# A change to a kernel

A Trainium2 kernel in raw Bass. Each change is traced through the code before it is run; then its result is given, and at the end why.

## The inputs

From the reference program:

~~~python
D_MODEL = 1024
BATCH = 1
SEQ = 2048
DEPTH = 1
DEC_BATCH = 8
DEC_SEQ = 8
PAST_LEN = 16384
PAGE_SIZE = 128
N_MIXERS = 2
SSM_WIDTH = D_MODEL // 2
SSM_GROUP = 16
SSM_GROUPS = SSM_WIDTH // SSM_GROUP
SSM_STATE = 64
SGU_WIDTH = D_MODEL
SGU_HEADS = 8
SGU_HEAD_DIM = SGU_WIDTH // SGU_HEADS
CHUNK = 128
N_EXPERT_GROUPS = 4
EXPERTS_PER_GROUP = 4
N_EXPERTS = N_EXPERT_GROUPS * EXPERTS_PER_GROUP
TOP_K = 2
D_EXPERT = D_MODEL // 4
EPS = 1e-6
kernel_name = "hybrid_s5_sgu_hmoe_step"
_drawn_inputs = setup_inputs
def setup_inputs(seed: int = 0) -> dict:
    key = jax.random.key(seed)
    ks = jax.random.split(key, 32)
    f32 = jnp.float32
    n = jnp.arange(SSM_STATE, dtype=f32)
    return {
        "x_prompt": _normal(ks[0], (BATCH, SEQ, D_MODEL), 1.0),
        "x_sample": _normal(ks[1], (DEC_BATCH, DEC_SEQ, D_MODEL), 1.0),
        "state_ssm_re": _normal(ks[2], (DEC_BATCH, SSM_GROUPS, SSM_STATE), 0.1),
        "state_ssm_im": _normal(ks[3], (DEC_BATCH, SSM_GROUPS, SSM_STATE), 0.1),
        "norm_mix": 1.0 + _normal(ks[4], (DEPTH, D_MODEL), 0.05),
        "norm_ffn": 1.0 + _normal(ks[5], (DEPTH, D_MODEL), 0.05),
        "norm_final": 1.0 + _normal(ks[6], (D_MODEL,), 0.05),
        "ssm_w_in": _normal(ks[7], (D_MODEL, SSM_WIDTH), D_MODEL ** -0.5),
        "ssm_lambda_re": -0.5 + _normal(ks[8], (SSM_GROUPS, SSM_STATE), 0.01),
        "ssm_lambda_im": math.pi * n[None, :] + _normal(ks[9], (SSM_GROUPS, SSM_STATE), 0.01),
        "ssm_log_step": jax.random.uniform(ks[10], (SSM_GROUPS,), f32, math.log(1e-3), math.log(1e-1)),
        "ssm_b_re": _normal(ks[11], (SSM_GROUPS, SSM_STATE, SSM_GROUP), (2 * SSM_GROUP) ** -0.5),
        "ssm_b_im": _normal(ks[12], (SSM_GROUPS, SSM_STATE, SSM_GROUP), (2 * SSM_GROUP) ** -0.5),
        "ssm_c_re": _normal(ks[13], (SSM_GROUPS, SSM_GROUP, SSM_STATE), (2 * SSM_STATE) ** -0.5),
        "ssm_c_im": _normal(ks[14], (SSM_GROUPS, SSM_GROUP, SSM_STATE), (2 * SSM_STATE) ** -0.5),
        "ssm_d": 1.0 + _normal(ks[15], (SSM_GROUPS, SSM_GROUP), 0.1),
        "ssm_w_out": _normal(ks[16], (SSM_WIDTH, 2 * D_MODEL), SSM_WIDTH ** -0.5),
        "sgu_w_in": _normal(ks[17], (D_MODEL, 2 * SGU_WIDTH), D_MODEL ** -0.5),
        "sgu_norm_g": 1.0 + _normal(ks[18], (SGU_WIDTH,), 0.05),
        "sgu_norm_b": _normal(ks[19], (SGU_WIDTH,), 0.02),
        "sgu_w_s": _normal(ks[20], (SGU_HEADS, CHUNK, CHUNK), CHUNK ** -0.5),
        "sgu_b_s": 1.0 + _normal(ks[21], (SGU_HEADS, CHUNK), 0.1),
        "sgu_w_out": _normal(ks[22], (SGU_WIDTH, D_MODEL), SGU_WIDTH ** -0.5),
        "moe_router_group": _normal(ks[23], (DEPTH, D_MODEL, N_EXPERT_GROUPS), D_MODEL ** -0.5),
        "moe_router_expert": _normal(ks[24], (DEPTH, D_MODEL, N_EXPERTS), D_MODEL ** -0.5),
        "moe_w_gate": _normal(ks[25], (DEPTH, N_EXPERTS, D_MODEL, D_EXPERT), D_MODEL ** -0.5),
        "moe_w_up": _normal(ks[26], (DEPTH, N_EXPERTS, D_MODEL, D_EXPERT), D_MODEL ** -0.5),
        "moe_w_down": _normal(ks[27], (DEPTH, N_EXPERTS, D_EXPERT, D_MODEL), D_EXPERT ** -0.5),
    }
def setup_inputs(seed=0):
    import zlib
    import numpy as np
    out = dict(_drawn_inputs(seed))
    spreads = {}
    factors = {}
    for name, (base, spread) in spreads.items():
        noise = np.random.default_rng([zlib.crc32(name.encode()), seed]).standard_normal(out[name].shape)
        drawn = base * np.exp(spread * noise) if base else spread * noise
        out[name] = jnp.asarray(drawn.astype(out[name].dtype))
    for name, factor in factors.items():
        out[name] = (out[name] * factor).astype(out[name].dtype)
    return out
~~~

## The kernel

This version passes the check below. Parts that the changes do not touch are left out, as marked.

~~~python
from contextlib import ExitStack
import concourse.bass as bass
from concourse import mybir
F32 = mybir.dt.float32
I32 = mybir.dt.int32
U32 = mybir.dt.uint32
F32R = mybir.dt.float32r
ALU = mybir.AluOpType
ACT = mybir.ActivationFunctionType
AX = mybir.AxisListType.X
ds = bass.ds
P = 128
D = 1024
SEQ, DECB, DECS = 2048, 8, 8
L = 8
NCH = DECB + SEQ // L
NP_CH = SEQ // L
NT = NCH * L
KD = D // P
W = 512
G, GC, ST = 32, 16, 64
PR = G // 2
CB = W // P
TT = -(-NT // P)
TF = NT // P
LAST = NT - TF * P
NG, NEG, NE = 4, 4, 16
DE = 256
SLOTS = (2 * NT + NE * (P - 1)) // P
EPS = 1e-6
INV_2PI = 0.15915494309189535
ROUND = 12582912.0
PI_HI, PI_MID, PI_LO = 6.28125, 0.0019350051879882812, 3.0199159819e-07
PI_IN = 3.1415925
RSQRT_SEED = 1597463007.0
EW = KD * 2 * DE + (DE // P) * D
CUTS, UP_CUTS = 3, 2
CW = EW // CUTS
FULL = 2 * NT // P
C_EXP, C_AT, C_NEXT, C_USED = (i * SLOTS for i in range(4))
SKIP = 1
NF = 4
def hybrid_kernel(nc, x_rows, x_cols, s0, par, b_in, c_in, d_in, gmix, gffn, gfin, w_in, w_out, w_route,
                  w_gu, w_dn, y_out, st_out):
    uD = nc.dram_tensor("u_by_step", (L, P, CB, NCH), F32, kind="Internal").ap()
    yD = nc.dram_tensor("y_by_block", (CB, P, 8, NCH), F32, kind="Internal").ap()
    x2D = nc.dram_tensor("x_sums", (NT + P, D), F32, kind="Internal").ap()
    xnD = nc.dram_tensor("x_normed", (NT, D), F32, kind="Internal").ap()
    outer = ExitStack()
    with outer:
        scope = [outer]
        def sb(name, shape, dt=F32):
            return scope[0].enter_context(nc.sbuf_tensor(name, shape, dt))
        def sem(name):
            return outer.enter_context(nc.semaphore(name))
        def cut(ap, n):
            return ap[0:n]
        pbig = outer.enter_context(nc.psum_tensor("pbig", [P, 8, 512], F32))
        ident = sb("ident", [P, P])
        ones = sb("ones", [P, P])
        upper = sb("upper", [P, P])
# ... lines 62 to 72 left out
        U = sb("U", [P, G, NCH])
        FO = sb("FO", [P, 2, PR, DECB + 1])
        mix = ExitStack()
        scope[0] = mix
        PAR = sb("PAR", [P, 3, PR])
        s0_sb = sb("s0_sb", [P, 2, PR, DECB])
        BC = sb("BC", [P, 4, PR, GC])
        d_sb = sb("d_sb", [P, G])
        gm_sb = sb("gm_sb", [P, KD])
        sm = sb("sm", [P, 10, PR])
        PW = sb("PW", [P, 3, L + 1, PR])
        PH = sb("PH", [P, 2, 8, PR])
        tq = sb("tq", [P, 2, PR * 4])
        BB = sb("BB", [P, 2, PR, GC])
        WT = sb("WT", [P, 2, PR, NP_CH])
        E = sb("E", [P, 2, PR, L * GC])
        CL = sb("CL", [P, 2, PR, (L + 1) * GC])
        T = sb("T", [P, G, L * GC])
# ... lines 91 to 96 left out
        AN = uT[1][:, :, :].rearrange("p b k -> p (b k)")[:, 0:5 * 9 * PR].rearrange("p (f l r) -> p f l r", f=5, l=9)
# ... lines 98 to 101 left out
        Kp = [sb(f"Kp{b}", [GC, 8, L * GC]) for b in range(2)]
        kd = sb("kd", [GC, 8, GC])
# ... lines 104 to 106 left out
        ES = [sb(f"ES{b}", [P, 2, P]) for b in range(2)]
        MZ = [sb(f"MZ{b}", [P, 2, 2, P]) for b in range(2)]
        NS = [sb(f"NS{b}", [P, 2, P]) for b in range(2)]
# ... lines 110 to 112 left out
        TS = [sb(f"TS{b}", [P, 2, P]) for b in range(2)]
# ... lines 114 to 137 left out
        WR = sb("WR", [P, 2 * EW])
        WH = sb("WH", [P, 2 * EW], F32R)
        WL = sb("WL", [P, 2 * EW], F32R)
# ... lines 141 to 147 left out
        EE = sb("EE", [P, TT, NG, NEG])
# ... lines 149 to 182 left out
        scope[0] = est
        fx = [sb(f"fx{b}", [P, D]) for b in range(NF)]
        fo = [sb(f"fo{b}", [P, D]) for b in range(NF)]
        fss = sb("fss", [P, NF])
        fnv = sb("fnv", [P, 2, NF])
        fj = sb("fj", [P, D])
        est.close()
        names = """par_in win_in con_in c_g1 c_pool dch w_scaled act_small pws_ready pool_chain cl_ready tabs_ready
            x_in0 x_in1 sq_done red_done ss_done var_done std_done um_done u_evac u_stored u_in
            k_done k_evac t_in t_zero tr_done mz_done v_done v_used es_done cp_done z_done scan_done turned_on sp_done k_full y_done gelu_done fo_done
            y_stored y_in dchb mz_zero st_stored
            wout_in w2_hi w2_lo ys_done ys_hi ys_lo a_done sig_done x2_done xn_done xr_in0 xr_in1 x2_st0 x2_st1 xn_st0 xn_st1 xt_done xt_evac rl_done rl_evac ssq_done dchc
            dchd dche exp_d cnt_done one_hot_done tbl_done ctl_done d_iota d_ready exp_in
            gat0 gat1 xgt_done xgt_evac xgt_lo gu_done h_done sl_done ht_done ht_evac hi_split lo_split dn_done dn_evac wts
acc_done spare_set f_in0 f_in1 f_in2 f_in3 f_sq f_out f_st0 f_st1 f_st2 f_st3 dchf f_std""".split()
        S = {n: sem(n) for n in names}
        block = outer.enter_context(nc.Block())
        def steps(eng, n, step):
            step(0, 0)
            step(1, 1)
            with eng.Fori(1, n // 2) as i:
                step(2 * i, 0)
                step(2 * i + 1, 1)
        def early(t, n=2):
            return isinstance(t, int) and t < n
        def used(eng, t):
            return eng.value_load(ctrl[0:1, ds(C_AT + t, 1)], min_val=0, max_val=EW) != SKIP
        class Chain:
            def __init__(self, eng, s):
                self.eng, self.s, self.n = eng, s, 0
            def __call__(self, ins):
                self.n += 1
                ins.then_inc(self.s, 1)
                self.eng.wait_ge(self.s, self.n)
        @block.sync
        def _(sp):
            for dst_, src in ((PAR[:, :, :], par), (s0_sb[:, :, :, :], s0), (BC[:, :, :, :], b_in),
                              (d_sb[:, :], d_in), (gm_sb[:, :], gmix)):
                sp.dma_start(dst_, src).then_inc(S["par_in"], 16)
            sp.dma_start(w1[:, :, :], w_in).then_inc(S["win_in"], 16)
            for j in range(2):
                sp.dma_start(xT[j][:, :, :], x_cols[j]).then_inc(S[f"x_in{j}"], 16)
            sp.dma_start(gf_b[:, :], gffn.partition_broadcast(P)).then_inc(S["con_in"], 16)
            sp.dma_start(gl_b[:, :], gfin.partition_broadcast(P)).then_inc(S["con_in"], 16)
            sp.dma_start(wr_sb[:, :, :], w_route).then_inc(S["con_in"], 16)
            for j in range(L):
                sp.wait_ge(S["u_evac"], CB * (j + 1))
                if j + 2 < L:
                    sp.wait_ge(S["sq_done"], j + 1)
                    sp.dma_start(xT[j % 2][:, :, :], x_cols[j + 2]).then_inc(S[f"x_in{j % 2}"], 16)
                sp.dma_start(uD[j], uT[j % 2][:, :, :]).then_inc(S["u_stored"], 16)
                sp.wait_ge(S["u_stored"], 16 * (j + 1))
                for cb in range(CB):
                    sp.dma_start(U[j * GC:(j + 1) * GC, cb * 8:(cb + 1) * 8, :],
                                 uD[j].rearrange("(g c) b k -> b c g k", c=GC)[cb]).then_inc(S["u_in"], 16)
                if j >= L - 4:
                    n = j - (L - 4)
                    sp.wait_ge(S["k_full"], n + 1)
                    sp.wait_ge(S["t_zero"], 1)
                    for i in range(L):
                        sp.dma_start(T[i * GC:(i + 1) * GC, n * 8:(n + 1) * 8, i * GC:L * GC],
                                     Kp[n % 2][:, :, 0:(L - i) * GC]).then_inc(S["t_in"], 16)
            sp.wait_ge(S["um_done"], CB * L)
            sp.wait_ge(S["tabs_ready"], 1)
            sp.wait_ge(S["t_in"], 16 * L * 4)
            sp.dma_start(w2[:, :, :], w_out).then_inc(S["wout_in"], 16)
            for cb in range(CB):
                sp.wait_ge(S["gelu_done"], 8 * (cb + 1))
                sp.dma_start(yD[cb], U[:, cb * 8:(cb + 1) * 8, :]).then_inc(S["y_stored"], 16)
                if cb == CB - 1:
                    sp.wait_ge(S["fo_done"], 2 * PR)
                    sp.wait_ge(S["y_done"], G)
                sp.wait_ge(S["y_stored"], 16 * (cb + 1))
                for g in range(8):
# ... lines 257 to 259 left out
            def c_load(t, b, rows=P):
                if not early(t):
                    sp.wait_ge(S["x2_done"], t - 1)
                sp.dma_start(cut(xr[b], rows)[:, :], x_rows[ds(t * P, rows), :]).then_inc(S[f"xr_in{b}"], 16)
            def c_store(t, b, rows=P):
                sp.wait_ge(S["x2_done"], t + 1)
                sp.dma_start(x2D[ds(t * P, rows), :], cut(x2[b], rows)[:, :]).then_inc(S[f"x2_st{b}"], 16)
                sp.wait_ge(S["xn_done"], t + 1)
                sp.dma_start(xnD[ds(t * P, rows), :], cut(xn[b], rows)[:, :]).then_inc(S[f"xn_st{b}"], 16)
# ... lines 269 to 293 left out
            def f_load(t, b, rows=P):
                sp.dma_start(cut(fx[b], rows)[:, :], x2D[ds(t * P, rows), :]).then_inc(S[f"f_in{b}"], 16)
            def f_store(t, b, rows=P):
                sp.wait_ge(S["f_out"], t + 1)
                sp.dma_start(y_out[ds(t * P, rows), :], cut(fo[b], rows)[:, :]).then_inc(S[f"f_st{b}"], 16)
# ... lines 299 to 314 left out
        def _(pool):
# ... lines 316 to 322 left out
            ch(pool.affine_select(out=upper[:, :], in_=upper[:, :], compare_op=ALU.is_gt, fill=0.0, base=0,
                                  pattern=[[1, P]], channel_multiplier=-1))
            pool.memset(T[:, :, :], 0.0).then_inc(S["t_zero"], 1)
            pool.wait_ge(S["pws_ready"], 1)
            def cmul(ore, oim, are, aim, bre, bim, ta, tb):
                ch(pool.tensor_tensor(ta, are, bre, ALU.mult))
                ch(pool.tensor_tensor(ore, aim, bim, ALU.mult))
                ch(pool.tensor_tensor(ore, ta, ore, ALU.subtract))
                ch(pool.tensor_tensor(ta, are, bim, ALU.mult))
                ch(pool.tensor_tensor(oim, aim, bre, ALU.mult))
                ch(pool.tensor_tensor(oim, ta, oim, ALU.add))
            m, hp = L + 1, PR // 2
            def v4(ap):
                return ap.rearrange("p r (d c) -> p r d c", c=GC)
            def over_c(ap, h):
                return ap[:, :, h].rearrange("p d r -> p r d").unsqueeze(3).to_broadcast([P, hp, m, GC])
            def over_d(ap, h):
                return ap[:, h, :].unsqueeze(2).to_broadcast([P, hp, m, GC])
            for h in (slice(0, hp), slice(hp, PR)):
                cre, cim = over_d(BC[:, 2, :, :], h), over_d(BC[:, 3, :, :], h)
# ... lines 343 to 353 left out
            for j in range(L):
                bre, bim = BB[:, 0, :, :], BB[:, 1, :, :]
                pre = PW[:, 0, L - 1 - j, :].unsqueeze(2).to_broadcast([P, PR, GC])
                pim = PW[:, 1, L - 1 - j, :].unsqueeze(2).to_broadcast([P, PR, GC])
                tj = p1[:, 0:PR * GC].rearrange("p (r c) -> p r c", c=GC)
                cmul(E[:, 0, :, j * GC:(j + 1) * GC], E[:, 1, :, j * GC:(j + 1) * GC], bre, bim, pre, pim, tj, None)
            ch(pool.memset(WT[:, 0, :, 0:1], 1.0))
            ch(pool.memset(WT[:, 1, :, 0:1], 0.0))
            for l in range(8):
                n = 1 << l
                for h in ((slice(0, PR),) if n < NP_CH // 2 else (slice(0, hp), slice(hp, PR))):
                    m = h.stop - h.start
                    pre = PH[:, 0, l, h].unsqueeze(2).to_broadcast([P, m, n])
                    pim = PH[:, 1, l, h].unsqueeze(2).to_broadcast([P, m, n])
                    tl = p1[:, 0:m * n].rearrange("p (r k) -> p r k", k=n)
                    cmul(WT[:, 0, h, n:2 * n], WT[:, 1, h, n:2 * n], WT[:, 0, h, 0:n], WT[:, 1, h, 0:n], pre, pim, tl, None)
            pre = PW[:, 0, L, :].unsqueeze(2).to_broadcast([P, PR, DECB])
            pim = PW[:, 1, L, :].unsqueeze(2).to_broadcast([P, PR, DECB])
            cmul(F0[:, 0, :, :], F0[:, 1, :, :], s0_sb[:, 0, :, :], s0_sb[:, 1, :, :], pre, pim,
                 p1[:, 0:PR * DECB].rearrange("p (r k) -> p r k", k=DECB), None)
            pool.memset(p1[:, 0:1], 0.0).then_inc(S["tabs_ready"], 1)
            pool.wait_ge(S["um_done"], CB * (L - 1))
            pool.wait_ge(S["sq_done"], L - 1)
            for b in range(2):
                pool.memset(MZ[b][:, :, :, :], 0.0).then_inc(S["mz_zero"], 1)
            pool.wait_ge(S["um_done"], CB * L)
            pool.wait_ge(S["u_evac"], CB * L)
            pool.wait_ge(S["u_stored"], 16 * L)
            for b in range(2):
                pool.memset(Sp[b][:, :, DECB:DECB + 1], 0.0).then_inc(S["mz_zero"], 1)
            pool.wait_ge(S["t_in"], 16 * L * 4)
            def b_copy(r, b):
                if not early(r):
                    pool.wait_ge(S["y_done"], 2 * r - 2)
                pool.tensor_copy(NS[b][:, :, :], CL[:, :, ds(r, 1), GC:(L + 1) * GC].rearrange("p a o k -> p a (o k)")).then_inc(S["cp_done"], 1)
                pool.tensor_copy(TS[b][:, :, :], T[:, ds(2 * r, 2), :]).then_inc(S["cp_done"], 1)
                pool.tensor_copy(Sp[b][:, :, 0:DECB], s0_sb[:, :, ds(r, 1), :].rearrange("p a o k -> p a (o k)")).then_inc(S["cp_done"], 1)
            def b_states(r, b):
                pool.wait_ge(S["turned_on"], 2 * r + 2)
                pool.tensor_tensor(Sp[b][:, 0, DECB + 1:NCH + 1], z[b][:, 0, :], r2[b][:, 1, :], ALU.subtract).then_inc(S["sp_done"], 1)
                pool.tensor_tensor(Sp[b][:, 1, DECB + 1:NCH + 1], z[b][:, 1, :], r2[b][:, 0, :], ALU.add).then_inc(S["sp_done"], 1)
                pool.wait_ge(S["sp_done"], 2 * r + 2)
                pool.tensor_copy(FO[:, :, ds(r, 1), DECB:DECB + 1].rearrange("p a o k -> p a (o k)"), Sp[b][:, :, NCH:NCH + 1]).then_inc(S["fo_done"], 2)
            for b in range(2):
                b_copy(b, b)
            for b in range(2):
                b_states(b, b)
            with pool.Fori(1, PR // 2) as i:
                for b in range(2):
                    b_copy(2 * i + b, b)
                for b in range(2):
                    b_states(2 * i + b, b)
            pool.wait_ge(S["y_in"], 16 * CB * 8)
            yflat = U[:, :, :].rearrange("p (b i) k -> p b (i k)", b=CB)
            def c_copy(t, b, rows=P):
                if not early(t):
                    pool.wait_ge(S["ys_lo"], t - 1)
                pool.tensor_copy(ys[b][:, :, 0:rows], yflat[:, :, ds(t * P, rows)]).then_inc(S["ys_done"], 1)
# ... lines 412 to 428 left out
            def gather(t):
                if t >= 2:
                    pool.wait_ge(S["xgt_done"], 2 * t - 2)
                pool.indirect_dma_start(xg[t % 2][:, :], None, xnD,
                                        bass.IndirectOffsetOnAxis(ap=token_of[:, t:t + 1], axis=0)).then_inc(S[f"gat{t % 2}"], 16)
            def scatter(t):
                pool.wait_ge(S["dn_evac"], t + 1)
                if t >= 1:
                    pool.wait_ge(S["acc_done"], 16 * t)
                pool.indirect_dma_start(x2D, bass.IndirectOffsetOnAxis(ap=sum_of[:, t:t + 1], axis=0), yo[t % 2][:, :], None,
                                        compute_op=ALU.add).then_inc(S["acc_done"], 16)
            def if_used(transfer, t):
                if t < FULL:
                    transfer(t)
                else:
                    with pool.If(used(pool, t)):
                        transfer(t)
# ... lines 446 to 452 left out
        def _(act):
# ... lines 454 to 461 left out
            def a_step(j, b):
                i = j // 2 if isinstance(j, int) else None
                act.wait_ge(S[f"x_in{b}"], 8 * (j - b) + 16)
                if not (isinstance(j, int) and j == 0):
                    act.wait_ge(S["red_done"], j)
                act.activation(sq[:, :, :], xT[b][:, :, :], ACT.Square).then_inc(S["sq_done"], 1)
                act.wait_ge(S["var_done"], j + 1)
                act.activation(rst[b][:, :], rst[b][:, :], ACT.Sqrt).then_inc(S["std_done"], 1)
            def k_out(n):
                act.wait_ge(S["k_done"], n + 1)
                if n >= 2:
                    act.wait_ge(S["t_in"], 16 * L * (n - 1))
                for h in range(2):
                    act.activation(Kp[n % 2][:, :, :].rearrange("c (r h) k -> c r h k", h=2)[:, :, h, :],
                                   pbig[0:GC, 6 + h, :].rearrange("p (g k) -> p g k", g=4), ACT.Copy).then_inc(S["k_evac"], 1)
            for j in range(L):
                a_step(j, j % 2)
                if j >= L - 4:
                    k_out(j - (L - 4))
            act.wait_ge(S["mz_zero"], 2)
            act.wait_ge(S["tabs_ready"], 1)
            def b_es(r, b):
                act.activation(ES[b][:, :, :], E[:, :, ds(r, 1), :].rearrange("p a o k -> p a (o k)"), ACT.Copy).then_inc(S["es_done"], 1)
            def b_mz(r, b, more=True):
                act.wait_ge(S["tr_done"], r + 1)
                if not early(r):
                    act.wait_ge(S["v_done"], r - 1)
                tr = pbig[:, 4 + 3 * b, 0:2 * P].rearrange("p (a m) -> p a m", a=2)
                act.activation(MZ[b][:, 0, :, 0:ST], tr[:, :, 0:ST], ACT.Copy).then_inc(S["mz_done"], 1)
                act.activation(MZ[b][:, 1, :, ST:P], tr[:, :, ST:P], ACT.Copy).then_inc(S["mz_done"], 1)
                if more:
                    b_es(r + 2, b)
            def b_gelu(r):
                for g in range(2):
                    act.wait_ge(S["y_done"], 2 * r + g + 1)
                    act.activation(U[:, ds(2 * r + g, 1), :].rearrange("p o k -> p (o k)"), pbig[:, 5 + g, 0:NCH],
                                   ACT.Gelu_apprx_tanh).then_inc(S["gelu_done"], 1)
            b_es(0, 0)
            b_es(1, 1)
            for r in range(6):
                b_mz(r, r % 2)
            b_gelu(0)
            b_gelu(1)
            with act.Fori(1, PR // 2 - 3) as i:
                for b in range(2):
                    b_mz(2 * i + (b + 4), b)
                for b in range(2):
                    b_gelu(2 * i + b)
            b_mz(PR - 2, 0, more=False)
# ... lines 511 to 513 left out
            act.wait_ge(S["wout_in"], 16)
            act.wait_ge(S["gelu_done"], G)
            act.wait_ge(S["fo_done"], 2 * PR)
            for n in (2, 3, 0, 1):
                c = slice(n * 512, (n + 1) * 512)
                act.activation(w2H[:, :, c], w2[:, :, c], ACT.Copy).then_inc(S["w2_hi"], 1)
            def c_y_hi(t, b, rows=P):
                act.wait_ge(S["ys_done"], t + 1)
                if not early(t):
                    act.wait_ge(S["a_done"], 4 * t - 4)
                act.activation(ysH[b][:, :, 0:rows], ys[b][:, :, 0:rows], ACT.Copy).then_inc(S["ys_hi"], 1)
            def c_gate(t, b, rows=P):
                if not early(t, 1):
                    act.wait_ge(S["x2_done"], t)
                for n in range(2):
                    act.wait_ge(S["a_done"], 4 * t + 3 + n)
                    act.activation(sg[0:rows, n * 512:(n + 1) * 512], pbig[0:rows, 2 + n, :], ACT.Sigmoid).then_inc(S["sig_done"], 1)
                act.wait_ge(S["x2_done"], t + 1)
                act.activation(junk[0:rows, :], x2[b][0:rows, :], ACT.Square, accum_out=ssq[0:rows, ds(t, 1)]).then_inc(S["ssq_done"], 1)
            def c_turned(t, rows=P):
                for n in range(2):
                    act.wait_ge(S["xt_done"], 2 * t + n + 1)
                    if n == 0 and not early(t, 1):
                        act.wait_ge(S["rl_done"], t)
                    act.activation(xnT[:, 4 * n:4 * n + 4, 0:rows],
                                   pbig[:, 4 + n, :].rearrange("p (a m) -> p a m", a=4)[:, :, 0:rows], ACT.Copy).then_inc(S["xt_evac"], 1)
            def c_routed(t, rows=P):
                act.wait_ge(S["rl_done"], t + 1)
                act.activation(logit[0:rows, ds(t, 1), :].rearrange("p o k -> p (o k)"), pbig[0:rows, 6, 0:20], ACT.Copy).then_inc(S["rl_evac"], 1)
# ... lines 543 to 579 left out
            def e_x(s, b):
                if not early(s):
                    act.wait_ge(S["gu_done"], s - 1)
                for n in range(2):
                    act.wait_ge(S["xgt_done"], 2 * s + n + 1)
                    act.activation(xgH[b][:, 4 * n:4 * n + 4, :], pbig[:, 4 + n, :].rearrange("p (a m) -> p a m", a=4), ACT.Copy).then_inc(S["xgt_evac"], 1)
            def e_silu(s, b):
                act.wait_ge(S["gu_done"], s + 1)
                if not early(s, 1):
                    act.wait_ge(S["h_done"], s)
                act.activation(sl[:, :], pbig[:, 6, 0:DE], ACT.Silu).then_inc(S["sl_done"], 1)
            def e_y(s, b, maybe=False):
                if maybe:
                    with act.If(used(act, s)):
                        e_y_out(s, b)
                    with act.Else():
                        act.wait_ge(S["dn_done"], s + 2)
                        act.wait_ge(S["dn_evac"], s)
                        act.nop().then_inc(S["dn_evac"], 1)
                else:
                    e_y_out(s, b)
            def e_y_out(s, b):
                act.wait_ge(S["dn_done"], s + 2)
                if not early(s):
                    act.wait_ge(S["acc_done"], 16 * s - 16)
                act.wait_ge(S["ctl_done"], 1)
                act.activation(yo[b][:, :].rearrange("p (a m) -> p a m", a=2), pbig[:, 0:2, :], ACT.Copy,
                               scale=cw_of[:, ds(s, 1)]).then_inc(S["dn_evac"], 1)
            def e_word(s):
                return act.value_load(ctrl[0:1, ds(C_NEXT + s, 1)], min_val=0, max_val=EW)
            def e_split(s, to, part):
                with act.If(to != SKIP):
                    if part == 0:
                        e = act.value_load(ctrl[0:1, ds(C_EXP + s, 1)], min_val=0, max_val=NE - 1)
                        act.wait_ge(S["wts"], e * 32 + 64)
                    if not early(s, 1):
                        act.wait_ge(S["dn_done"] if part else S["gu_done"], s + part)
                    act.wait_ge(S["ctl_done"], 1)
                    for c in (range(UP_CUTS), range(UP_CUTS, CUTS))[part]:
                        act.activation(WH[:, ds(to + c * CW, CW)], WR[:, ds(to + c * CW, CW)], ACT.Copy).then_inc(S["hi_split"], 1)
# ... lines 620 to 636 left out
            def four(i, maybe):
                to = e_word(4 * i + 2)
                for n in range(2, 6):
                    to = e_act(4 * i + n, n % 2, to, ahead=n < 5, maybe=maybe)
# ... lines 641 to 649 left out
            def f_norm(t, b, rows=P):
                act.wait_ge(S[f"f_in{b}"], 16 * (t // NF) + 16 if isinstance(t, int) else 4 * (t - b) + 16)
                act.activation(fj[0:rows, :], fx[b][0:rows, :], ACT.Square, accum_out=fss[0:rows, b:b + 1]).then_inc(S["f_sq"], 1)
                act.wait_ge(S["f_sq"], t + 1)
                if not early(t, NF):
                    act.wait_ge(S["f_out"], t - NF + 1)
                act.activation(fnv[0:rows, 0, b:b + 1], fss[0:rows, b:b + 1], ACT.Sqrt, scale=1.0 / D,
                               bias=epsc[0:rows, 0:1]).then_inc(S["f_std"], 1)
# ... lines 658 to 664 left out
        def _(pe):
            def k_groups(n):
                pe.wait_ge(S["cl_ready"], 1)
                if n >= 1:
                    pe.wait_ge(S["k_evac"], 2 * n)
                for h in range(2):
                    for q in range(4):
                        r = 4 * n + q
                        for a in range(2):
                            mm = pe.matmul(pbig[0:GC, 6 + h, q * P:(q + 1) * P], BB[h * ST:(h + 1) * ST, a, r, :],
                                           CL[h * ST:(h + 1) * ST, a, r, 0:L * GC], start=(a == 0), stop=(a == 1))
                mm.then_inc(S["k_done"], 1)
            pe.wait_ge(S["w_scaled"], KD)
            pe.wait_ge(S["c_pool"], 1)
            for j in range(L):
                b = j % 2
                if j >= L - 4:
                    k_groups(j - (L - 4))
                pe.wait_ge(S[f"x_in{b}"], 16 * (j // 2 + 1))
                for cb in range(CB):
                    if j >= 1:
                        pe.wait_ge(S["u_evac"], CB * (j - 1) + cb + 1)
                    for k in range(KD):
                        mm = pe.matmul(pbig[:, cb, 0:NCH], w1[:, k, cb * P:(cb + 1) * P], xT[b][:, k, :],
                                       start=(k == 0), stop=(k == KD - 1))
                    mm.then_inc(S["um_done"], 1)
                    if cb == 0:
                        pe.wait_ge(S["red_done"], j + 1)
                        pe.matmul(pbig[:, 4 + b, 0:NCH], ones[:, :], red[b][:, :], start=True, stop=True).then_inc(S["ss_done"], 1)
            pe.wait_ge(S["k_evac"], 8)
            pe.wait_ge(S["var_done"], L)
            def b_turn(r, b):
                pe.wait_ge(S["es_done"], r + 1)
                if not early(r):
                    pe.wait_ge(S["mz_done"], 2 * r - 2)
                for a in range(2):
                    mm = pe.transpose(pbig[:, 4 + 3 * b, a * P:(a + 1) * P], ES[b][:, a, :], ident[:, :])
                mm.then_inc(S["tr_done"], 1)
            def b_state(r, b):
                pe.wait_ge(S["mz_done"], 2 * r + 2)
                if not early(r):
                    pe.wait_ge(S["v_used"], r - 1)
                for a in range(2):
                    for g in range(2):
                        mm = pe.matmul(pbig[:, 2 * b + a, 0:NCH], MZ[b][:, g, a, :],
                                       U[:, ds(2 * r + g, 1), :].rearrange("p o k -> p (o k)"),
                                       start=(g == 0), stop=(g == 1))
                mm.then_inc(S["v_done"], 1)
            def b_out(r, b):
                pe.wait_ge(S["cp_done"], 3 * r + 3)
                pe.wait_ge(S["sp_done"], 2 * r + 2)
                for g in range(2):
                    if not early(r, 1):
                        pe.wait_ge(S["gelu_done"], 2 * r - 1 + g)
                    h = g * ST
                    out = pbig[:, 5 + g, 0:NCH]
                    pe.matmul(out, TS[b][:, g, :], U[:, ds(2 * r + g, 1), :].rearrange("p o k -> p (o k)"), start=True, stop=False)
                    pe.matmul(out, NS[b][h:h + ST, 0, :], Sp[b][h:h + ST, 0, 0:NCH], start=False, stop=False)
                    pe.matmul(out, NS[b][h:h + ST, 1, :], Sp[b][h:h + ST, 1, 0:NCH], start=False, stop=True).then_inc(S["y_done"], 1)
            def b_two(step, r):
                step(r, 0)
                step(r + 1, 1)
# ... lines 727 to 740 left out
            b_two(b_out, PR - 2)
            pe.wait_ge(S["gelu_done"], G)
            pe.wait_ge(S["con_in"], 48)
            def c_proj(t, b, ns, rows=P):
                if 2 in ns:
                    pe.wait_ge(S["ys_lo"], t + 1)
                for n in ns:
                    if early(t, 1):
                        pe.wait_ge(S["w2_lo"], (2, 3, 0, 1).index(n) + 1)
                    if not early(t, 1):
                        pe.wait_ge(S["sig_done" if n >= 2 else "x2_done"], 2 * t - 3 + n if n >= 2 else t)
                    for k in range(CB):
                        c = slice(n * 512, (n + 1) * 512)
# ... lines 754 to 757 left out
            def c_turn(t, b, rows=P):
                pe.wait_ge(S["xn_done"], t + 1)
                for n in range(2):
                    if not early(t, 1):
                        pe.wait_ge(S["xt_evac"], 2 * t - 1 + n)
                    for k in range(4):
                        mm = pe.transpose(pbig[:, 4 + n, k * P:k * P + rows], xn[b][0:rows, (4 * n + k) * P:(4 * n + k + 1) * P],
                                          ident[0:rows, 0:rows])
                    mm.then_inc(S["xt_done"], 1)
            def c_logit(t, rows=P):
                pe.wait_ge(S["xt_evac"], 2 * t + 2)
                if not early(t, 1):
                    pe.wait_ge(S["rl_evac"], t)
                for k in range(KD):
                    mm = pe.matmul(pbig[0:rows, 6, 0:20], xnT[:, k, 0:rows], wr_sb[:, k, :], start=(k == 0), stop=(k == KD - 1))
                mm.then_inc(S["rl_done"], 1)
            def c_step(t, b, rows=P, prev=2):
                c_proj(t, b, (2, 3), rows)
                if prev > 1:
                    c_logit(t - 2)
                c_proj(t, b, (0, 1), rows)
                if prev > 0:
                    c_turn(t - 1, 1 - b)
# ... lines 781 to 800 left out
            def e_turn(s, b, at=None):
                if at is None:
                    e_turn_rows(s, b)
                else:
                    with pe.If(at != SKIP):
                        e_turn_rows(s, b)
                    with pe.Else():
                        pe.wait_ge(S["xgt_lo"], 2 * s)
                        pe.nop().then_inc(S["xgt_done"], 2)
            def e_turn_rows(s, b):
                pe.wait_ge(S[f"gat{b}"], 8 * (s - b) + 16)
                for n in range(2):
                    if not early(s, 1):
                        pe.wait_ge(S["xgt_evac"], 2 * s - 1 + n)
                        pe.wait_ge(S["xgt_lo"], 2 * s - 1 + n)
                    for k in range(4):
                        mm = pe.transpose(pbig[:, 4 + n, k * P:(k + 1) * P], xg[b][:, (4 * n + k) * P:(4 * n + k + 1) * P], ident[:, :])
                    mm.then_inc(S["xgt_done"], 1)
# ... lines 819 to 831 left out
            def e_up_products(s, b, off):
                for k in range(KD):
                    w = ds(off + k * 2 * DE, 2 * DE)
                    pe.matmul(pbig[:, 6, :], xgH[b][:, k, :], WH[:, w], start=(k == 0), stop=False)
                    pe.matmul(pbig[:, 6, :], xgH[b][:, k, :], WL[:, w], start=False, stop=False)
                pe.wait_ge(S["xgt_lo"], 2 * s + 2)
                for k in range(KD):
                    mm = pe.matmul(pbig[:, 6, :], xgL[b][:, k, :], WH[:, ds(off + k * 2 * DE, 2 * DE)], start=False, stop=(k == KD - 1))
                mm.then_inc(S["gu_done"], 1)
            def e_hturn(s, b):
                pe.wait_ge(S["h_done"], s + 1)
                if not early(s, 1):
                    pe.wait_ge(S["ht_evac"], s)
                for k in range(2):
                    mm = pe.transpose(pbig[:, 7, k * P:(k + 1) * P], hh[b][:, k * P:(k + 1) * P], ident[:, :])
                mm.then_inc(S["ht_done"], 1)
# ... lines 848 to 860 left out
            def e_down_products(s, b, off):
                for n in range(2):
                    for k in range(2):
                        w = ds(off + (KD * 2 * DE + k * D + n * 512), 512)
                        pe.matmul(pbig[:, n, :], hTH[b][:, k, :], WH[:, w], start=(k == 0), stop=False)
                        pe.matmul(pbig[:, n, :], hTH[b][:, k, :], WL[:, w], start=False, stop=False)
                        mm = pe.matmul(pbig[:, n, :], hTL[b][:, k, :], WH[:, w], start=False, stop=(k == 1))
                mm.then_inc(S["dn_done"], 1)
            def words(s):
                return (pe.value_load(ctrl[0:1, ds(C_AT + s, 1)], min_val=0, max_val=EW),
                        pe.value_load(ctrl[0:1, ds(C_EXP + s, 1)], min_val=0, max_val=NE - 1))
            def e_step(s, b, before, last=False, maybe=False, turned=False):
                now = words(s)
                if before and not turned:
                    e_hturn(s - 1, 1 - b)
                e_up(s, b, *now, maybe)
                if not last:
                    e_turn(s + 1, 1 - b, words(s + 1)[0] if maybe else None)
                if before:
                    e_down(s - 1, 1 - b, *before, maybe)
                return now
# ... lines 882 to 884 left out
            def four(i, maybe):
                now = words(4 * i + 1)
                for n in range(2, 6):
                    now = e_step(4 * i + n, n % 2, now, maybe=maybe, turned=maybe and n == 2)
# ... lines 889 to 901 left out
        def _(dve):
# ... lines 903 to 931 left out
            def cmul(ore, oim, are, aim, bre, bim, ta, tb):
                ch(tt(ta, are, bre, ALU.mult))
                ch(tt(tb, aim, bim, ALU.mult))
                ch(tt(ore, ta, tb, ALU.subtract))
                ch(tt(ta, are, bim, ALU.mult))
                ch(tt(tb, aim, bre, ALU.mult))
                ch(tt(oim, ta, tb, ALU.add))
# ... lines 939 to 943 left out
            for lo in (1, 2, 4):
                def bc(a):
                    return PW[:, a, lo:lo + 1, :].to_broadcast([P, lo, PR])
                v0 = tq[:, 0, 0:lo * PR].rearrange("p (d r) -> p d r", r=PR)
                v1 = tq[:, 1, 0:lo * PR].rearrange("p (d r) -> p d r", r=PR)
# ... lines 949 to 961 left out
            ch(tt(q0, PW[:, 1, 1, :], lr, ALU.mult))
            ch(tt(q1, nr, li, ALU.mult))
            ch(tt(q0, q0, q1, ALU.subtract))
            ch(tt(ci, q0, den, ALU.mult))
            crb, cib = cr.unsqueeze(2).to_broadcast([P, PR, GC]), ci.unsqueeze(2).to_broadcast([P, PR, GC])
            bt0 = uT[0][:, 0, 0:PR * GC].rearrange("p (r c) -> p r c", c=GC)
            bt1 = uT[0][:, 1, 0:PR * GC].rearrange("p (r c) -> p r c", c=GC)
            cmul(BB[:, 0, :, :], BB[:, 1, :, :], BC[:, 0, :, :], BC[:, 1, :, :], crb, cib, bt0, bt1)
            dve.memset(sm[:, 9, :], 0.0).then_inc(S["pws_ready"], 1)
            for j in range(L):
                b = j % 2
                dve.wait_ge(S["sq_done"], j + 1)
                dve.tensor_reduce(red[b][:, :], sq[:, :, :].rearrange("p k n -> p n k"), AX, ALU.add).then_inc(S["red_done"], 1)
                dve.wait_ge(S["ss_done"], j + 1)
                ts(rst[b][:, :], pbig[:, 4 + b, 0:NCH], 1.0 / D, EPS, ALU.mult, ALU.add).then_inc(S["var_done"], 1)
                dve.wait_ge(S["std_done"], j + 1)
                ch(dve.reciprocal(rst[b][:, :], rst[b][:, :]))
                if j >= 2:
                    dve.wait_ge(S["u_stored"], 16 * (j - 1))
                for cb in range(CB):
                    dve.wait_ge(S["um_done"], CB * j + cb + 1)
                    tt(uT[b][:, cb, :], pbig[:, cb, 0:NCH], rst[b][:, :], ALU.mult).then_inc(S["u_evac"], 1)
                if j >= L - 4:
                    n = j - (L - 4)
                    ch(tt(kd[:, :, :], ident[0:GC, 0:GC].unsqueeze(1).to_broadcast([GC, 8, GC]),
                          d_sb[0:GC, n * 8:(n + 1) * 8].unsqueeze(2).to_broadcast([GC, 8, GC]), ALU.mult))
                    dve.wait_ge(S["k_evac"], 2 * n + 2)
                    tt(Kp[n % 2][:, :, 0:GC], Kp[n % 2][:, :, 0:GC], kd[:, :, :], ALU.add).then_inc(S["k_full"], 1)
            dve.wait_ge(S["tabs_ready"], 1)
            dve.wait_ge(S["u_stored"], 16 * L)
            dve.wait_ge(S["um_done"], CB * L)
            dve.wait_ge(S["mz_zero"], 4)
            def b_scans(i, first=False):
                pairs = [(2 * i + b, b) for b in range(2)]
                turn = [[WT[:, a:a + 1, ds(r, 1), :].rearrange("p a o k -> p a (o k)").to_broadcast([P, 2, NP_CH]) for a in range(2)]
                        for r, b in pairs]
                for r, b in pairs:
                    dve.wait_ge(S["v_done"], r + 1)
                    v = pbig[:, 2 * b:2 * b + 2, DECB:NCH]
                    if not first:
                        dve.wait_ge(S["turned_on"], 2 * r - 2)
                    tt(r1[b][:, :, :], v, turn[b][0], ALU.mult).then_inc(S["dchb"], 1)
                    if not first:
                        dve.wait_ge(S["sp_done"], 2 * r - 2)
                    tt(r2[b][:, :, :], v, turn[b][1], ALU.mult).then_inc(S["dchb"], 1)
                for r, b in pairs:
                    dve.wait_ge(S["dchb"], 2 * r + 2)
                    tt(FO[:, :, ds(r, 1), 0:DECB].rearrange("p a o k -> p a (o k)"), pbig[:, 2 * b:2 * b + 2, 0:DECB],
                       F0[:, :, ds(r, 1), :].rearrange("p a o k -> p a (o k)"), ALU.add).then_inc(S["v_used"], 1)
                    tt(z[b][:, 0, :], r1[b][:, 0, :], r2[b][:, 1, :], ALU.add).then_inc(S["z_done"], 1)
                    tt(z[b][:, 1, :], r1[b][:, 1, :], r2[b][:, 0, :], ALU.subtract).then_inc(S["z_done"], 1)
                for r, b in pairs:
                    dve.wait_ge(S["z_done"], 2 * r + 2)
                    mg = mag8[:, ds(r, 1)].to_broadcast([P, NP_CH])
                    for a in range(2):
                        dve.tensor_tensor_scan(r1[b][:, a, :], mg, z[b][:, a, :], 0.0, ALU.mult, ALU.add).then_inc(S["scan_done"], 1)
                for r, b in pairs:
                    dve.wait_ge(S["scan_done"], 2 * r + 2)
                    tt(z[b][:, :, :], r1[b][:, :, :], turn[b][0], ALU.mult).then_inc(S["turned_on"], 1)
                    tt(r2[b][:, :, :], r1[b][:, :, :], turn[b][1], ALU.mult).then_inc(S["turned_on"], 1)
            b_scans(0, first=True)
            with dve.Fori(1, PR // 2) as i:
                b_scans(i)
            dve.wait_ge(S["con_in"], 48)
            dve.wait_ge(S["gelu_done"], G)
            for m, n in enumerate((2, 3, 0, 1)):
                c = slice(n * 512, (n + 1) * 512)
                dve.wait_ge(S["w2_hi"], m + 1)
                tt(w2L[:, :, c], w2[:, :, c], w2H[:, :, c].bitcast(F32), ALU.subtract).then_inc(S["w2_lo"], 1)
            def c_y_lo(t, b, rows=P):
                dve.wait_ge(S["ys_hi"], t + 1)
                tt(ysL[b][:, :, 0:rows], ys[b][:, :, 0:rows], ysH[b][:, :, 0:rows].bitcast(F32), ALU.subtract).then_inc(S["ys_lo"], 1)
            NC = 12
            def c_mix(t, b, rows=P):
                at = [0]
                def lk(ins):
                    at[0] += 1
                    ins.then_inc(S["dchc"], 1)
                    dve.wait_ge(S["dchc"], NC * t + at[0])
# ... lines 1041 to 1076 left out
            def b4(ap):
                return ap.unsqueeze(2).to_broadcast(n3)
            def first_max(oh, src, mx, ta):
                dch(dve.tensor_reduce(mx, src, AX, ALU.max))
                dch(tt(ta, src, b4(mx), ALU.is_equal))
                dch(tt(ta, ta, desc[:, :].unsqueeze(1).to_broadcast(n3), ALU.mult))
                dch(dve.tensor_reduce(R1[11][:, :], ta, AX, ALU.max))
                dch(tt(oh, ta, b4(R1[11][:, :]), ALU.is_equal))
# ... lines 1085 to 1141 left out
                def over(ap, n):
                    return ap.unsqueeze(2).to_broadcast([P, TT, n])
# ... lines 1144 to 1155 left out
            def word(c):
                return ctrl[:, c:c + SLOTS]
# ... lines 1158 to 1176 left out
            def e_x_lo(s, b):
                for n in range(2):
                    dve.wait_ge(S["xgt_evac"], 2 * s + n + 1)
                    if n == 0 and not early(s):
                        dve.wait_ge(S["gu_done"], s - 1)
                    tt(xgL[b][:, 4 * n:4 * n + 4, :], pbig[:, 4 + n, :].rearrange("p (a m) -> p a m", a=4),
                       xgH[b][:, 4 * n:4 * n + 4, :].bitcast(F32), ALU.subtract).then_inc(S["xgt_lo"], 1)
            def e_h(s, b):
                dve.wait_ge(S["sl_done"], s + 1)
                if not early(s):
                    dve.wait_ge(S["ht_done"], s - 1)
                tt(hh[b][:, :], sl[:, :], pbig[:, 6, DE:2 * DE], ALU.mult).then_inc(S["h_done"], 1)
            def e_ht(s, b):
                dve.wait_ge(S["ht_done"], s + 1)
                if not early(s):
                    dve.wait_ge(S["dn_done"], s)
                ht = pbig[:, 7, 0:2 * P].rearrange("p (a m) -> p a m", a=2)
                dve.tensor_copy(hTH[b][:, :, :], ht).then_inc(S["dche"], 1)
                dve.wait_ge(S["dche"], s + 1)
                tt(hTL[b][:, :, :], ht, hTH[b][:, :, :].bitcast(F32), ALU.subtract).then_inc(S["ht_evac"], 1)
            def e_word(s):
                return dve.value_load(ctrl[0:1, ds(C_NEXT + s, 1)], min_val=0, max_val=EW)
            def e_split(s, to, part):
                with dve.If(to != SKIP):
                    e = dve.value_load(ctrl[0:1, ds(C_EXP + s, 1)], min_val=0, max_val=NE - 1)
                    for c in (range(UP_CUTS), range(UP_CUTS, CUTS))[part]:
                        dve.wait_ge(S["hi_split"], e * CUTS + (CUTS + c + 1))
                        dve.wait_ge(S["ctl_done"], 1)
                        w = ds(to + c * CW, CW)
                        tt(WL[:, w], WR[:, w], WH[:, w].bitcast(F32), ALU.subtract).then_inc(S["lo_split"], 1)
# ... lines 1207 to 1223 left out
            def four(i):
                to = e_word(4 * i + 2)
                for n in range(2, 6):
                    to = e_step(4 * i + n, n % 2, to, ahead=n < 5)
# ... lines 1228 to 1235 left out
            def f_scale(t, b, rows=P):
                dve.wait_ge(S["f_std"], t + 1)
                dve.reciprocal(fnv[0:rows, 1, b:b + 1], fnv[0:rows, 0, b:b + 1]).then_inc(S["dchf"], 1)
                dve.wait_ge(S["dchf"], t + 1)
                if not early(t, NF):
                    dve.wait_ge(S[f"f_st{b}"], 16 * (t // NF) if isinstance(t, int) else 4 * (t - b))
                stt(fo[b][0:rows, :], fx[b][0:rows, :], fnv[0:rows, 1, b:b + 1], gl_b[0:rows, :], ALU.mult, ALU.mult).then_inc(S["f_out"], 1)
            for b in range(NF):
# ... lines 1244 to 1248 left out
def kernel(**inputs):
# ... lines 1250 to 1253 left out
    def order(p, s):
        rows = np.concatenate([s.reshape(NCH - NP_CH, L, -1), p.reshape(NP_CH, L, -1)], 0)
        return np.ascontiguousarray(rows.transpose(1, 0, 2))
    def states(x):
        x = x.reshape(x.shape[:-2] + (PR, 2, ST))
        x = np.moveaxis(x, (-2, -1, -3), (0, 1, 2))
        x = x.reshape((P, PR) + x.shape[3:])
        return x
# ... lines 1262 to 1267 left out
    def chans(v):
        return v.reshape(PR, 2, ST, GC).transpose(1, 2, 0, 3).reshape(P, PR, GC)
# ... lines 1270 to 1285 left out
    ins = {k: nc.dram_tensor(f"in_{k}", v.shape, mybir.dt.from_np(v.dtype), kind="ExternalInput").ap()
           for k, v in arrays.items()}
    y_out = nc.dram_tensor("out_y", (NT, D), F32, kind="ExternalOutput").ap()
    st_out = nc.dram_tensor("out_st", (P, 2, PR, DECB + 1), F32, kind="ExternalOutput").ap()
# ... lines 1290 to 1299 left out
~~~

## The check

Each version is built for the chip and then run in the instruction-level simulator with its race detector on. The run must end, and the outputs must be finite and agree with the reference within bounds. A version can fail by a data race, a semaphore race, a deadlock, NaN or inf, wrong values, a read of memory that it has not written, or a refusal by the build. The simulator fills memory that was never written with NaN and refuses most reads of bytes that still belong to an earlier tile.

## Change 1, to the kernel above

~~~diff
--- before.py
+++ after.py
@@ -39,6 +39,7 @@
 FULL = 2 * NT // P
 C_EXP, C_AT, C_NEXT, C_USED = (i * SLOTS for i in range(4))
 SKIP = 1
+K_FROM = L - 3
 NF = 4
 def hybrid_kernel(nc, x_rows, x_cols, s0, par, b_in, c_in, d_in, gmix, gffn, gfin, w_in, w_out, w_route,
                   w_gu, w_dn, y_out, st_out):
@@ -225,6 +226,12 @@
             sp.dma_start(gf_b[:, :], gffn.partition_broadcast(P)).then_inc(S["con_in"], 16)
             sp.dma_start(gl_b[:, :], gfin.partition_broadcast(P)).then_inc(S["con_in"], 16)
             sp.dma_start(wr_sb[:, :, :], w_route).then_inc(S["con_in"], 16)
+            def toeplitz(n):
+                sp.wait_ge(S["k_full"], n + 1)
+                sp.wait_ge(S["t_zero"], 1)
+                for i in range(L):
+                    sp.dma_start(T[i * GC:(i + 1) * GC, n * 8:(n + 1) * 8, i * GC:L * GC],
+                                 Kp[n % 2][:, :, 0:(L - i) * GC]).then_inc(S["t_in"], 16)
             for j in range(L):
                 sp.wait_ge(S["u_evac"], CB * (j + 1))
                 if j + 2 < L:
@@ -235,13 +242,9 @@
                 for cb in range(CB):
                     sp.dma_start(U[j * GC:(j + 1) * GC, cb * 8:(cb + 1) * 8, :],
                                  uD[j].rearrange("(g c) b k -> b c g k", c=GC)[cb]).then_inc(S["u_in"], 16)
-                if j >= L - 4:
-                    n = j - (L - 4)
-                    sp.wait_ge(S["k_full"], n + 1)
-                    sp.wait_ge(S["t_zero"], 1)
-                    for i in range(L):
-                        sp.dma_start(T[i * GC:(i + 1) * GC, n * 8:(n + 1) * 8, i * GC:L * GC],
-                                     Kp[n % 2][:, :, 0:(L - i) * GC]).then_inc(S["t_in"], 16)
+                if j >= K_FROM:
+                    toeplitz(j - K_FROM)
+            toeplitz(3)
             sp.wait_ge(S["um_done"], CB * L)
             sp.wait_ge(S["tabs_ready"], 1)
             sp.wait_ge(S["t_in"], 16 * L * 4)
@@ -381,7 +384,7 @@
             pool.wait_ge(S["u_stored"], 16 * L)
             for b in range(2):
                 pool.memset(Sp[b][:, :, DECB:DECB + 1], 0.0).then_inc(S["mz_zero"], 1)
-            pool.wait_ge(S["t_in"], 16 * L * 4)
+            pool.wait_ge(S["t_in"], 16 * L * 3)
             def b_copy(r, b):
                 if not early(r):
                     pool.wait_ge(S["y_done"], 2 * r - 2)
@@ -398,6 +401,7 @@
                 b_copy(b, b)
             for b in range(2):
                 b_states(b, b)
+            pool.wait_ge(S["t_in"], 16 * L * 4)
             with pool.Fori(1, PR // 2) as i:
                 for b in range(2):
                     b_copy(2 * i + b, b)
@@ -476,8 +480,8 @@
                                    pbig[0:GC, 6 + h, :].rearrange("p (g k) -> p g k", g=4), ACT.Copy).then_inc(S["k_evac"], 1)
             for j in range(L):
                 a_step(j, j % 2)
-                if j >= L - 4:
-                    k_out(j - (L - 4))
+                if j >= K_FROM:
+                    k_out(j - K_FROM)
             act.wait_ge(S["mz_zero"], 2)
             act.wait_ge(S["tabs_ready"], 1)
             def b_es(r, b):
@@ -498,6 +502,7 @@
                                    ACT.Gelu_apprx_tanh).then_inc(S["gelu_done"], 1)
             b_es(0, 0)
             b_es(1, 1)
+            k_out(3)
             for r in range(6):
                 b_mz(r, r % 2)
             b_gelu(0)
@@ -678,8 +683,8 @@
             pe.wait_ge(S["c_pool"], 1)
             for j in range(L):
                 b = j % 2
-                if j >= L - 4:
-                    k_groups(j - (L - 4))
+                if j >= K_FROM:
+                    k_groups(j - K_FROM)
                 pe.wait_ge(S[f"x_in{b}"], 16 * (j // 2 + 1))
                 for cb in range(CB):
                     if j >= 1:
@@ -691,6 +696,7 @@
                     if cb == 0:
                         pe.wait_ge(S["red_done"], j + 1)
                         pe.matmul(pbig[:, 4 + b, 0:NCH], ones[:, :], red[b][:, :], start=True, stop=True).then_inc(S["ss_done"], 1)
+            k_groups(3)
             pe.wait_ge(S["k_evac"], 8)
             pe.wait_ge(S["var_done"], L)
             def b_turn(r, b):
@@ -968,6 +974,13 @@
             bt1 = uT[0][:, 1, 0:PR * GC].rearrange("p (r c) -> p r c", c=GC)
             cmul(BB[:, 0, :, :], BB[:, 1, :, :], BC[:, 0, :, :], BC[:, 1, :, :], crb, cib, bt0, bt1)
             dve.memset(sm[:, 9, :], 0.0).then_inc(S["pws_ready"], 1)
+            def k_diagonal(n):
+                if n >= 1:
+                    dve.wait_ge(S["k_full"], n)
+                ch(tt(kd[:, :, :], ident[0:GC, 0:GC].unsqueeze(1).to_broadcast([GC, 8, GC]),
+                      d_sb[0:GC, n * 8:(n + 1) * 8].unsqueeze(2).to_broadcast([GC, 8, GC]), ALU.mult))
+                dve.wait_ge(S["k_evac"], 2 * n + 2)
+                tt(Kp[n % 2][:, :, 0:GC], Kp[n % 2][:, :, 0:GC], kd[:, :, :], ALU.add).then_inc(S["k_full"], 1)
             for j in range(L):
                 b = j % 2
                 dve.wait_ge(S["sq_done"], j + 1)
@@ -981,12 +994,9 @@
                 for cb in range(CB):
                     dve.wait_ge(S["um_done"], CB * j + cb + 1)
                     tt(uT[b][:, cb, :], pbig[:, cb, 0:NCH], rst[b][:, :], ALU.mult).then_inc(S["u_evac"], 1)
-                if j >= L - 4:
-                    n = j - (L - 4)
-                    ch(tt(kd[:, :, :], ident[0:GC, 0:GC].unsqueeze(1).to_broadcast([GC, 8, GC]),
-                          d_sb[0:GC, n * 8:(n + 1) * 8].unsqueeze(2).to_broadcast([GC, 8, GC]), ALU.mult))
-                    dve.wait_ge(S["k_evac"], 2 * n + 2)
-                    tt(Kp[n % 2][:, :, 0:GC], Kp[n % 2][:, :, 0:GC], kd[:, :, :], ALU.add).then_inc(S["k_full"], 1)
+                if j >= K_FROM:
+                    k_diagonal(j - K_FROM)
+            k_diagonal(3)
             dve.wait_ge(S["tabs_ready"], 1)
             dve.wait_ge(S["u_stored"], 16 * L)
             dve.wait_ge(S["um_done"], CB * L)
~~~

### Trace

1. The hunks, in order.
   - A constant `K_FROM = L - 3` = 5 is added.
   - SP: the T-building block becomes `toeplitz(n)`, called with n = 0, 1, 2 at j = 5, 6, 7 and with n = 3 after the loop. It touches Kp, T, k_full, t_zero and t_in.
   - Pool: the t_in wait before the first `b_copy` drops from 512 to 384, and a wait for 512 is added before the Fori.
   - ACT: `k_out` moves to j = 5..7, with `k_out(3)` after the two `b_es`. It touches banks 6 and 7, Kp and k_evac.
   - PE: `k_groups` moves to j = 5..7, with `k_groups(3)` after the loop (banks 6 and 7).
   - DVE: `k_diagonal(n)` gains a k_full wait and is called at j = 5..7 and after the loop (kd, Kp, k_full).

2. Call counts. The loop has j = 5, 6, 7, so `j - K_FROM` = 0, 1, 2, and each queue has exactly one tail call with 3. k_done ends at 4, k_evac at 8, k_full at 4 and t_in at 4*8*16 = 512. These match `pe.wait_ge(S["k_evac"], 8)` and SP's `16 * L * 4`.

3. Deadlock, n = 0 to 2. PE at j = 5 runs `k_groups(0)` on cl_ready. ACT finishes `a_step(5)`, then `k_out(0)` brings k_evac to 2. DVE after u_evac 24 sets k_full to 1. SP at j = 5 has already issued the load of x_cols[7] before its wait on k_full, so x is not starved. At j = 6, `k_groups(1)` needs k_evac 2, then k_evac reaches 4 and k_full 2. At j = 7, `k_groups(2)` needs k_evac 4. `k_out(2)` needs t_in 128, from `toeplitz(0)`, which SP issued at its j = 5. DVE's j = 7 needs u_stored 96, from SP's j = 5. SP's j = 7 needs u_evac 32, which DVE gives before `k_diagonal(2)`. No cycle.

4. Deadlock, tail. `k_groups(3)` needs k_evac 6, given by `k_out(2)` inside ACT's loop. ACT then waits for mz_zero 2 and tabs_ready 1. Pool gives tabs_ready after the tables, and mz_zero 2 after um_done 28 and sq_done 7, all reached in the loops without t_in. `b_es` has no wait. `k_out(3)` needs k_done 4 and t_in 256. `toeplitz(1)` needs k_full 2 and t_zero 1. Then k_evac is 8, DVE's `k_diagonal(3)` gives k_full 4, and `toeplitz(3)` completes t_in at 512.

5. Does Pool close a ring by waiting for 512 before its Fori? Its `b_states(0)` and `b_states(1)` need turned_on 2 and 4 from DVE, which need v_done 1 and 2. PE needs mz_done 2 and 4, and ACT runs the first `b_mz` after `k_out(3)`. None of those needs cp_done of a later pair. SP's `toeplitz(3)` waits on DVE's k_full 4, which DVE gives before `b_scans`. The ring stays open.

6. Does Pool read T too early? `b_copy(r)` reads `T[:, ds(2 * r, 2), :]`: groups 0..3 for r = 0, 1. `toeplitz(0)` writes groups 0..7 and `toeplitz(3)` writes 24..31, so the transfer possibly in flight is disjoint from the read. r = 2 reads groups 4 and 5, and the last trip reads 28..31, after the new wait for 512.

7. Is 384 a sound threshold? The DMAs of `toeplitz(2)` and `toeplitz(3)` can be in flight together: the latter needs k_full 4, whose chain waits only for t_in 256. The Trainium skill (DMA: Bandwidth & Descriptors) warns that with a shared semaphore a later transfer's increments can fill an earlier one's count. The total is exact only at 512. For the check, all 32 transfers come from SP on one semaphore. ACT's unchanged `t_in >= 16 * L * (n - 1)` is partial in the same way: in the former order `k_out(3)` at 256 could meet `toeplitz(2)` in flight, because var_done 8 follows k_full 3 on DVE. A detector that objected to partial counts on this queue would meet that form in the unmodified code. In addition the region Pool needs is three stages older than the last transfer. A remaining doubt, not a shown failure.

8. Kp reuse. `k_out(2)` writes Kp[0] after t_in 128, and `k_out(3)` writes Kp[1] after t_in 256. `toeplitz(1)` itself followed k_full 2, so DVE's in-place add on Kp[1] precedes its read. DVE's add for n = 3 waits for k_evac 8. The numbers are unchanged.

9. kd on DVE. For n = 2 to 3 the calls are now adjacent. The Vector page says the drain does not make a same-engine read-after-write safe. `dve.wait_ge(S["k_full"], n)` waits for 3, the increment on the add that reads kd, before kd is rewritten. The product goes through `ch`, so it completes before the add. `ch` counts at build time in issue order, so its numbers stay consistent.

10. PSUM banks 6 and 7. `k_groups(3)` rewrites them after k_evac 6. In that window DVE reads banks 0..3 and 4 + b, disjoint. `b_turn` writes banks 4 and 7 only after `k_evac` 8 and var_done 8. Bank 6 for `b_out` and bank 7 for `b_turn(1)` follow that same wait.

11. Which orders are lost because `k_groups(3)` now follows um_done 32? It reads BB and CL. Writers that waited only for um_done 32 are Pool's Sp memset and `b_copy`, and DVE's `b_scans`. `b_scans` starts with v_done 1, behind mz_done 2, behind `k_out(3)`, behind k_done 4. So r1, r2 and z are written only after PE's reads of BB and CL. Pool writes NS and TS, which have their own tensors, and Sp. The declaration of Sp is left out; its memset's waits on u_evac and u_stored fit storage shared with uT, not BB or CL. CL itself must live on for NS. The load of w2 waits for t_in 512, which implies `k_groups(3)` done.

12. ACT's `b_es` before `k_out(3)` writes ES only. PE reads it after es_done, so moving it earlier relative to the evacuation touches nothing shared. Do bank 0..3 writes of `b_state` still follow DVE's last evacuation? `b_state` reads U, and U's last loads follow SP's `u_evac` 32. The PE waits for it fall in left-out lines that the diff does not alter.

13. Legality and names. No new instruction form appears: the same matmul, copies and DMAs, with shapes as before. Every tail function is defined before its call, and K_FROM is at module level. No memory is added.

14. Weighing. Counts agree, the chain of waits is acyclic, and every Kp, kd, PSUM and T access has a wait. The riskiest new access is Pool's read of T for r = 0, 1 under t_in 384, closed by `pool.wait_ge(S["t_in"], 16 * L * 3)` over groups disjoint from `toeplitz(3)`. The shared-count caveat of step 7 and the unseen storage of Sp are the only doubts. The forecast is a pass.

Verdict before the run: it passes the check (chance of passing: 85 in 100).

### Result

The version failed with a semaphore race.

~~~text
SemaphoreRace: Pool (I-752) waits for semaphore $125 t_in >= 384, which can be met by SP (I-153) (incremented it to 272), SP (I-154) (incremented it to 288), SP (I-155) (incremented it to 304), SP (I-156) (incremented it to 320), SP (I-157) (incremented it to 336), SP (I-158) (incremented it to 352), SP (I-159) (incremented it to 368), SP (I-160) (incremented it to 384) and also by SP (I-156) (incremented it to 320), SP (I-157) (incremented it to 336), SP (I-158) (incremented it to 352), SP (I-159) (incremented it to 368), SP (I-160) (incremented it to 384), SP (I-163) (incremented it to 400), SP (I-164) (incremented it to 416), SP (I-165) (incremented it to 432): on hardware the wait may pass after either.
~~~

## Trying a fix

Step 7 found this fault but dismissed it. Pool's 384 counts I-153 to I-160, `toeplitz(2)`; I-163 to I-165, from `toeplitz(3)`, can replace three. The tail call removed the intervening `u_stored` wait. SP must order `toeplitz(3)` after t_in 384, which keeps Pool's early copy.

~~~diff
--- before.py
+++ after.py
@@ -245,4 +245,5 @@
                 if j >= K_FROM:
                     toeplitz(j - K_FROM)
+            sp.wait_ge(S["t_in"], 16 * L * 3)
             toeplitz(3)
             sp.wait_ge(S["um_done"], CB * L)
~~~

SP now issues the last eight transfers only after all 24 counted ones have completed, so no later increment can stand in for one of them. The new wait needs only transfers already issued and closes no ring. The totals stay at 512. The remaining risk is the left-out storage: NS, TS or Sp might share bytes with Kp or kd, which Pool's early copies could overwrite. Their earlier waits make that unlikely. Chance of passing: 85 in 100.

The patched version passed the check.

The run confirms that the added wait closes the race; the patched version was not run on a chip. It cures the fault and gives up issuing `toeplitz(3)` while `toeplitz(2)` is in flight; Pool's early copies stay. "SP must order" is too strong: a separate semaphore for `toeplitz(3)` also makes 384 a total. The forecast's sharing of bytes with Kp or kd was a guess at left-out lines; the run reported none.

## Why change 1 failed

A wait for a partial count of DMA increments is exact only if each uncounted increment is ordered after the wait or after the increments it counts. The Trainium skill (DMA: Bandwidth & Descriptors) gives the hardware ground: transfers in flight on one semaphore can fill each other's counts. Before the change Pool waited for 512, the total, which no other set can make. The page reports stale data from such counts on a chip. Here the fault is in the count: a pass at 384 may leave transfers of `toeplitz(2)` unfinished, but those write groups 16..23, and Pool reads only groups 0..3, from `toeplitz(0)`, before its wait for 512. Stale data in this kernel was neither shown nor tried on a chip.

The trace in hindsight. Step 7 found the overlap and the page's warning, then set both aside: "all 32 transfers come from SP on one semaphore". A partial count on a semaphore shared by transfers in flight together is the hazard, and the common queue does not order the completions. "three stages older than the last transfer" is a right count, but age alone is not an order.

Step 6 is right that the groups are disjoint from `toeplitz(3)`, but that does not make the count exact. Step 14 is false where it rests the pass on the wait at 384: 384 does not name which transfers of `toeplitz(2)` and `toeplitz(3)` landed.

Step 7 also called ACT's `act.wait_ge(S["t_in"], 16 * L * (n - 1))` partial in the same way. The printed code differs there. Between two stages called in the loop, SP issues a store to uD and waits for it with `sp.wait_ge(S["u_stored"], 16 * (j + 1))`. By the page, a semaphore increment lands only after every earlier write from its engine. With 128 partitions on the store and 16 on the T transfers, both use 16 engines, so that wait likely also settles the stage before. It covers `toeplitz(0)` before `toeplitz(1)` and `toeplitz(1)` before `toeplitz(2)`, which serves ACT's 128 and 256, in step 8 too. Only the tail call had no such wait in front of it. The patched version passed with ACT's waits unchanged, which agrees with this reading. Step 9's order on kd stands.

To carry over. When a wait on a DMA semaphore is lowered from the total to a partial count, check that each increment that the wait does not count is ordered after the wait or after the increments that it counts; disjoint destinations and a common issuing queue do not make the count exact.
